# Tail of the MoE phase: earlier loading and adding of the scattered rows, earlier sample residual, and a per-tile final normalisation

A Trainium2 kernel in raw Bass, reviewed for correctness before it was run.

## The reference

~~~python
import jax, jax.numpy as jnp
from jax import lax
import numpy as np
D_MODEL = 1024
BATCH = 1
SEQ = 256
DEPTH = 1
DEC_BATCH = 8
DEC_SEQ = 1
PAST_LEN = 2048
PAGE_SIZE = 128
POOL_WIDTH = 1024
POOL_WINDOWS = (2, 4, 8, 16)
POOL_GROUPS = len(POOL_WINDOWS)
POOL_GROUP_WIDTH = POOL_WIDTH // POOL_GROUPS
POOL_BUF = max(POOL_WINDOWS) - 1
RET_HEADS = 4
RET_QK_DIM = D_MODEL // RET_HEADS
RET_V_DIM = 2 * D_MODEL // RET_HEADS
RET_QK_WIDTH = RET_HEADS * RET_QK_DIM
RET_V_WIDTH = RET_HEADS * RET_V_DIM
RET_CHUNK = 128
ROPE_BASE = 10000.0
IN_SIZES = (POOL_WIDTH, RET_QK_WIDTH, RET_QK_WIDTH, RET_V_WIDTH, RET_V_WIDTH, D_MODEL, D_MODEL)
IN_WIDTH = sum(IN_SIZES)
IN_SPLITS = tuple(int(s) for s in np.cumsum(IN_SIZES)[:-1])
N_EXPERTS = 32
TOP_K = 4
D_EXPERT = D_MODEL
SWIGLU_LIMIT = 7.0
SWIGLU_ALPHA = 1.702
N_MOD = 6
EPS = 1e-6
kernel_name = "pool_retention_moe_adaln_decode_step"
def rmsnorm(x, g=None):
    xf = x.astype(jnp.float32)
    y = xf * lax.rsqrt(jnp.mean(xf * xf, axis=-1, keepdims=True) + EPS)
    if g is not None:
        y = y * g.astype(jnp.float32)
    return y.astype(x.dtype)
def retention_log_decay():
    return jnp.log(1.0 - jnp.power(2.0, -5.0 - jnp.arange(RET_HEADS, dtype=jnp.float32)))
def rotary(x, pos):
    half = x.shape[-1] // 2
    inv = jnp.power(ROPE_BASE, -jnp.arange(half, dtype=jnp.float32) / half)
    ang = pos.astype(jnp.float32)[:, None] * inv[None, :]
    cos, sin = jnp.cos(ang), jnp.sin(ang)
    x1, x2 = x[..., :half], x[..., half:]
    return jnp.concatenate([x1 * cos - x2 * sin, x2 * cos + x1 * sin], axis=-1)
def pool_mixer(u, buf, pos0, w_pool, pool_scale):
    T = u.shape[1]
    L = POOL_BUF
    ext = jnp.concatenate([buf.astype(jnp.float32), u.astype(jnp.float32)], axis=1)
    cs = jnp.concatenate([jnp.zeros_like(ext[:, :1]), jnp.cumsum(ext, axis=1)], axis=1)
    end = cs[:, L + 1:L + 1 + T]
    pos = pos0 + jnp.arange(T, dtype=jnp.int32)
    outs = []
    for gi, w in enumerate(POOL_WINDOWS):
        sl = slice(gi * POOL_GROUP_WIDTH, (gi + 1) * POOL_GROUP_WIDTH)
        start = cs[:, L + 1 - w:L + 1 - w + T, sl]
        cnt = jnp.minimum(w, pos + 1).astype(jnp.float32)[None, :, None]
        pooled = (end[..., sl] - start) / cnt - ext[:, L:, sl]
        outs.append(jnp.einsum('btc,cd->btd', pooled, w_pool[gi].astype(jnp.float32)))
    y = jnp.concatenate(outs, axis=-1) * pool_scale.astype(jnp.float32)
    new_buf = ext[:, -L:]
    return y.astype(u.dtype), new_buf
def retention_block(q, k, v, S, log_gamma):
    C = q.shape[2]
    i = jnp.arange(C, dtype=jnp.float32)
    diff = i[:, None] - i[None, :]
    lg = log_gamma[:, None, None]
    decay = jnp.where(diff[None] >= 0, jnp.exp(lg * jnp.maximum(diff, 0.0)[None]), 0.0)
    scores = jnp.einsum('bhid,bhjd->bhij', q, k) * decay[None]
    q_dec = q * jnp.exp(log_gamma[:, None] * (i + 1.0)[None])[None, :, :, None]
    o = jnp.einsum('bhij,bhjv->bhiv', scores, v) + jnp.einsum('bhid,bhdv->bhiv', q_dec, S)
    k_dec = k * jnp.exp(log_gamma[:, None] * (C - 1.0 - i)[None])[None, :, :, None]
    S_new = jnp.exp(log_gamma * C)[None, :, None, None] * S + jnp.einsum('bhjd,bhjv->bhdv', k_dec, v)
    return o, S_new
def retention(q, k, v, S0, log_gamma):
    B, H, T, _ = q.shape
    C = RET_CHUNK if T % RET_CHUNK == 0 else T
    NC = T // C
    def to_chunks(a):
        return jnp.moveaxis(a.reshape(B, H, NC, C, a.shape[-1]), 2, 0)
    def step(S, qkv):
        qc, kc, vc = qkv
        o, S = retention_block(qc, kc, vc, S, log_gamma)
        return S, o
    S, o = lax.scan(step, S0, (to_chunks(q), to_chunks(k), to_chunks(v)))
    o = jnp.moveaxis(o, 0, 2).reshape(B, H, T, -1)
    return o, S
def token_mixer(h, pool_buf, ret_state, pos0, w_in, w_pool, pool_scale, w_up_pool, w_up_ret, w_out):
    B, T, _ = h.shape
    proj = h @ w_in
    u, q, k, v, g_ret, g_a, g_b = jnp.split(proj, IN_SPLITS, axis=-1)
    y_a, new_buf = pool_mixer(u, pool_buf, pos0, w_pool, pool_scale)
    pos = pos0 + jnp.arange(T, dtype=jnp.int32)
    def heads(a, d):
        return jnp.transpose(a.astype(jnp.float32).reshape(B, T, RET_HEADS, d), (0, 2, 1, 3))
    qh = rotary(heads(q, RET_QK_DIM), pos)
    kh = rotary(heads(k, RET_QK_DIM), pos) * (RET_QK_DIM ** -0.5)
    vh = heads(v, RET_V_DIM)
    o, S_new = retention(qh, kh, vh, ret_state.astype(jnp.float32), retention_log_decay())
    o = rmsnorm(o)
    o = jnp.transpose(o, (0, 2, 1, 3)).reshape(B, T, RET_V_WIDTH)
    y_b = (jax.nn.silu(g_ret.astype(jnp.float32)) * o).astype(h.dtype)
    merged = jax.nn.sigmoid(g_a) * (y_a @ w_up_pool) + jax.nn.sigmoid(g_b) * (y_b @ w_up_ret)
    return merged @ w_out, new_buf, S_new
def moe(h, w_router, b_router, w_expert_in, b_expert_in, w_expert_out, b_expert_out):
    B, T, D = h.shape
    xf = h.reshape(B * T, D)
    logits = (xf @ w_router + b_router).astype(jnp.float32)
    top_val, top_idx = lax.top_k(logits, TOP_K)
    top_w = jax.nn.softmax(top_val, axis=-1)
    comb = jnp.sum(jax.nn.one_hot(top_idx, N_EXPERTS, dtype=jnp.float32) * top_w[..., None], axis=1)
    y = jnp.zeros((B * T, D), jnp.float32)
    for e in range(N_EXPERTS):
        hh = (xf @ w_expert_in[e] + b_expert_in[e]).astype(jnp.float32)
        gate = jnp.minimum(hh[:, :D_EXPERT], SWIGLU_LIMIT)
        lin = jnp.clip(hh[:, D_EXPERT:], -SWIGLU_LIMIT, SWIGLU_LIMIT)
        act = ((lin + 1.0) * gate * jax.nn.sigmoid(SWIGLU_ALPHA * gate)).astype(h.dtype)
        y = y + comb[:, e:e + 1] * (act @ w_expert_out[e] + b_expert_out[e]).astype(jnp.float32)
    return y.astype(h.dtype).reshape(B, T, D)
def layer(x, c, pool_buf, ret_state, pos0, w_ada, b_ada, norm1_g, w_in, w_pool, pool_scale,
          w_up_pool, w_up_ret, w_out, norm2_g, w_router, b_router,
          w_expert_in, b_expert_in, w_expert_out, b_expert_out):
    mod = jax.nn.silu(c) @ w_ada + b_ada
    sh1, sc1, gt1, sh2, sc2, gt2 = jnp.split(mod[:, None, :], N_MOD, axis=-1)
    h = rmsnorm(x, norm1_g) * (1.0 + sc1) + sh1
    mix, new_buf, new_state = token_mixer(h, pool_buf, ret_state, pos0, w_in, w_pool, pool_scale,
                                          w_up_pool, w_up_ret, w_out)
    x = x + gt1 * mix
    h = rmsnorm(x, norm2_g) * (1.0 + sc2) + sh2
    x = x + gt2 * moe(h, w_router, b_router, w_expert_in, b_expert_in, w_expert_out, b_expert_out)
    return x, new_buf, new_state
def setup_inputs(seed: int = 0) -> dict:
    key = jax.random.key(seed)
    ks = jax.random.split(key, 24)
    f32 = jnp.float32
    D, E, F = D_MODEL, N_EXPERTS, D_EXPERT
    def nrm(k, shape, scale):
        return jax.random.normal(k, shape, f32) * scale
    return {
        "x_prompt": nrm(ks[0], (BATCH, SEQ, D), 1.0),
        "x_sample": nrm(ks[1], (DEC_BATCH, DEC_SEQ, D), 1.0),
        "c_prompt": nrm(ks[2], (BATCH, D), 1.0),
        "c_sample": nrm(ks[3], (DEC_BATCH, D), 1.0),
        "state_pool": nrm(ks[4], (DEPTH, DEC_BATCH, POOL_BUF, POOL_WIDTH), 1.0),
        "state_ret": nrm(ks[5], (DEPTH, DEC_BATCH, RET_HEADS, RET_QK_DIM, RET_V_DIM), 1.0),
        "w_ada": nrm(ks[6], (DEPTH, D, N_MOD * D), 0.5 * D ** -0.5),
        "b_ada": nrm(ks[7], (DEPTH, N_MOD * D), 0.02),
        "norm1_g": 1.0 + nrm(ks[8], (DEPTH, D), 0.1),
        "w_in": nrm(ks[9], (DEPTH, D, IN_WIDTH), D ** -0.5),
        "w_pool": nrm(ks[10], (DEPTH, POOL_GROUPS, POOL_GROUP_WIDTH, POOL_GROUP_WIDTH), POOL_GROUP_WIDTH ** -0.5),
        "pool_scale": 1.0 + nrm(ks[11], (DEPTH, POOL_WIDTH), 0.1),
        "w_up_pool": nrm(ks[12], (DEPTH, POOL_WIDTH, D), POOL_WIDTH ** -0.5),
        "w_up_ret": nrm(ks[13], (DEPTH, RET_V_WIDTH, D), RET_V_WIDTH ** -0.5),
        "w_out": nrm(ks[14], (DEPTH, D, D), D ** -0.5),
        "norm2_g": 1.0 + nrm(ks[15], (DEPTH, D), 0.1),
        "w_router": nrm(ks[16], (DEPTH, D, E), D ** -0.5),
        "b_router": nrm(ks[17], (DEPTH, E), 0.01),
        "w_expert_in": nrm(ks[18], (DEPTH, E, D, 2 * F), D ** -0.5),
        "b_expert_in": nrm(ks[19], (DEPTH, E, 2 * F), 0.01),
        "w_expert_out": nrm(ks[20], (DEPTH, E, F, D), F ** -0.5),
        "b_expert_out": nrm(ks[21], (DEPTH, E, D), 0.01),
        "final_norm_g": 1.0 + nrm(ks[22], (D,), 0.1),
    }
def reference(x_prompt, x_sample, c_prompt, c_sample, state_pool, state_ret,
              w_ada, b_ada, norm1_g, w_in, w_pool, pool_scale, w_up_pool, w_up_ret, w_out,
              norm2_g, w_router, b_router, w_expert_in, b_expert_in, w_expert_out, b_expert_out,
              final_norm_g):
    xp, xs = x_prompt, x_sample
    pool_p, ret_p, pool_s, ret_s = [], [], [], []
    for l in range(DEPTH):
        weights = (w_ada[l], b_ada[l], norm1_g[l], w_in[l], w_pool[l], pool_scale[l],
                   w_up_pool[l], w_up_ret[l], w_out[l], norm2_g[l], w_router[l], b_router[l],
                   w_expert_in[l], b_expert_in[l], w_expert_out[l], b_expert_out[l])
        buf0 = jnp.zeros((xp.shape[0], POOL_BUF, POOL_WIDTH), jnp.float32)
        S0 = jnp.zeros((xp.shape[0], RET_HEADS, RET_QK_DIM, RET_V_DIM), jnp.float32)
        xp, nb_p, ns_p = layer(xp, c_prompt, buf0, S0, 0, *weights)
        xs, nb_s, ns_s = layer(xs, c_sample, state_pool[l], state_ret[l], PAST_LEN, *weights)
        pool_p.append(nb_p.astype(x_prompt.dtype))
        ret_p.append(ns_p.astype(x_prompt.dtype))
        pool_s.append(nb_s.astype(state_pool.dtype))
        ret_s.append(ns_s.astype(state_ret.dtype))
    y_prompt = rmsnorm(xp, final_norm_g)
    y_sample = rmsnorm(xs, final_norm_g)
    new_pool_prompt = jnp.stack(pool_p, axis=0)
    new_ret_prompt = jnp.stack(ret_p, axis=0)
    new_pool_sample = jnp.stack(pool_s, axis=0)
    new_ret_sample = jnp.stack(ret_s, axis=0)
    return (y_prompt, y_sample, new_pool_prompt, new_ret_prompt, new_pool_sample, new_ret_sample)
_drawn_inputs = setup_inputs
def setup_inputs(seed=0):
    import zlib
    import numpy as np
    out = dict(_drawn_inputs(seed))
    spreads = {}
    factors = {'pool_scale': 2.763, 'b_router': 7.716, 'b_expert_in': 29.991, 'b_expert_out': 36.611}
    for name, (base, spread) in spreads.items():
        noise = np.random.default_rng([zlib.crc32(name.encode()), seed]).standard_normal(out[name].shape)
        drawn = base * np.exp(spread * noise) if base else spread * noise
        out[name] = __import__('jax').numpy.asarray(drawn.astype(out[name].dtype))
    for name, factor in factors.items():
        out[name] = (out[name] * factor).astype(out[name].dtype)
    return out
~~~

## The kernel before

This version passed the check below.

Parts that the change does not touch are left out, as marked.

~~~python
from contextlib import ExitStack
import numpy as np
import concourse.bass as bass
from concourse import mybir
F32 = mybir.dt.float32
F32R = mybir.dt.float32r
BF16 = mybir.dt.bfloat16
U32 = mybir.dt.uint32
I32 = mybir.dt.int32
ALU = mybir.AluOpType
ACT = mybir.ActivationFunctionType
AX = mybir.AxisListType.X
P = 128
D = 1024
KC = D // P
TP, TS = 256, 8
T = TP + TS
NB = 1 + TS
COL = 512
HEADS, QK, VD = 4, 256, 512
IN_W = 9 * D
NCH = IN_W // P
U0, Q0, K0, V0, G0, GA0, GB0 = 0, 8, 16, 24, 40, 56, 64
WINDOWS = (2, 4, 8, 16)
BUF = 15
E = 32
TOPK = 4
LIMIT, ALPHA, EPS = 7.0, 1.702, 1e-6
PAST = 2048
GROUP = 32
ADA_CHUNKS = 12
ADA_FIRST = 4
ADA_TURNED = (7, 4, 7)
IN_BLOCKS = IN_W // COL
IN_ORDER = (0, 1, 4, 5, 2, 3, 6, 7, 8, 9, 10, 11, 12, 13, 14, 15, 16, 17)
PLAIN = 10
STATE_AT = [(11, 2), (11, 3)] + [(p, j) for p in range(12, 16) for j in range(3)] + [(16, 0), (16, 1)]
HEADS_AT = {(9, 3): (0,), (10, 1): (1, 2), (10, 2): (3,), (10, 3): (4,), (11, 0): (5, 6), (11, 1): (7,)}
SCORES_AT = {(9, 2): 0, (9, 3): 1, (10, 2): 2, (10, 3): 3}
SPOTS = 4
EARLY_STATES = 6
V_TURNED = (4, 7, 5, 6)
RING = 3
PAD = 16
EXT = PAD + TP
POOL_GW = D // len(WINDOWS)
SKIP = 4096.0
SLOTS = 32
SIDES = P // SLOTS
QUARTER = D // SIDES
OVERS = 8
ITEMS = E + T * TOPK // SLOTS
SLOT_STEPS = 2
DUES, BASES = 264, 384
ACC = 4
FED_OUT, FED_SAMPLES, FED_ROWS, FED_ALL = (2, 7, 10), (3, 8), 6, 11
BEGIN_AT = 24
SUM_ROWS, SUM_SAMPLES, SUM_ALL = 5, (2, 4, 6), 7
CHUNKS = 6
GAMMA = [float(np.exp(np.log(np.float32(1) - np.float32(2) ** np.float32(-5 - h)))) for h in range(HEADS)]
TILES = [(0, P), (P, P), (TP, TS)]
CONST = {}
_at = 0
for _name, _w in [("ident", P), ("iota", P), ("selc", T), ("iota3", 3 * E), ("slotval", 3), ("over", 8), ("eye96", 36),
                  ("ones", P), ("upper", P), ("align", 1), ("cos", T), ("sin", T), ("decay", HEADS * TP), ("kdecay", 2 * HEADS),
                  ("sel", TS * P), ("eye8", TS * TS), ("cntinv", 4 * TP),
                  ("slot", P), ("skip", 1)]:
    CONST[_name] = (_at, _w)
    _at += _w
CONST_W = _at
EARLY_W = CONST["ones"][0] + P
def constant_table():
    t = np.zeros((P, CONST_W), np.float32)
    def put(name, a):
        a = np.asarray(a, np.float32).reshape(a.shape[0], -1)
        t[:a.shape[0], CONST[name][0]:CONST[name][0] + a.shape[1]] = a
    pos = np.concatenate([np.arange(TP), np.full(TS, PAST)]).astype(np.float32)
    inv = np.power(np.float32(10000.0), -np.arange(P, dtype=np.float32) / np.float32(P)).astype(np.float32)
    ang = (inv[:, None] * pos[None, :]).astype(np.float32)
    put("cos", np.cos(ang))
    put("sin", np.sin(ang))
    lg = np.log(1.0 - 2.0 ** (-5.0 - np.arange(HEADS)))
    j, i = np.arange(P)[:, None], np.arange(TP)[None, :]
    put("decay", np.stack([np.where(i >= j, np.exp(g * np.maximum(i - j, 0)), 0.0) for g in lg], 1))
    put("kdecay", np.stack([np.exp(g * (TP - 1 - (np.arange(P) + P * a))) for a in range(2) for g in lg], 1))
    put("ident", np.eye(P))
    put("upper", np.triu(np.ones((P, P)), 1))
    put("ones", np.ones((P, P)))
    put("sel", np.repeat((np.arange(96)[:, None] % GROUP == np.arange(TS)[None, :])[:, :, None], P, 2))
    put("eye8", np.tile(np.eye(TS).reshape(1, -1), (P, 1)))
    put("iota", np.tile(np.arange(P), (P, 1)))
    put("cntinv", np.tile(np.stack([1.0 / np.minimum(w, np.arange(TP) + 1) for w in WINDOWS]).reshape(1, -1), (P, 1)))
# ... lines 93 to 96 left out
    put("over", np.tile(SLOTS * np.arange(1, OVERS + 1), (P, 1)))
    put("slot", np.tile(np.arange(P) % SLOTS, (P, 1)))
    put("skip", np.full((P, 1), SKIP))
    put("eye96", np.tile(np.eye(E), (3, 1)))
    return t
def trunk_kernel(nc, x_prompt, x_sample, c_prompt, c_sample, state_pool, state_ret, w_ada, b_ada, norm1_g, w_in,
# ... lines 103 to 105 left out
    moe_rows = nc.dram_tensor("moe_rows", (T, D), F32, kind="Internal").ap()
    kept_rows = nc.dram_tensor("kept_rows", (2, NB, D), F32, kind="Internal").ap()
    ctx = ExitStack()
    with ctx:
# ... lines 110 to 213 left out
        top[0] = v_at + 14848
        gate_side = new("gate_side", [P, QUARTER])
        last_i = new("last_i", [P, 1], I32)
        gate_sample = new("gate_sample", [SIDES * TS, QUARTER])
        out_rows = new("out_rows", [P, QUARTER])
        gated = new("gated", [P, QUARTER])
        slot_rows = new("slot_rows", [P, TP])
        slot_samples = new("slot_samples", [P, SIDES * TS])
        sample_sum = new("sample_sum", [SIDES * TS, QUARTER])
        slot_f = new("slot_f", [P, 1])
        zero_h = new("zero_h", [P, COL], BF16)
        gate_all = new("gate_all", [P, D])
        assert top[0] <= v_at + 27136
        top[0] = v_at + 27136
        sample_rows = new("sample_rows", [SIDES * TS, QUARTER])
        top[0] = v_at + 27136 + size([NB, D])
        late_at = top[0]
# ... lines 231 to 252 left out
        bias_out = new("bias_out", [96, SLOTS], BF16)
        upper_h = new("upper_h", [P, P], BF16)
        ones_h = new("ones_h", [P, P], BF16)
        mask_h = new("mask_h", [P, 3, E], BF16)
        sh_q = new("sh_q", [P, QUARTER])
        assert top[0] <= nc.sbuf_usable_end, (top[0], nc.sbuf_usable_end)
        ct_at = dead_at - 4 * CONST["ones"][0]
        kdec_late = at("kdec_late", [P, 2, QK], ct_at + 4 * CONST["cos"][0])
        v_late = at("v_late", [P, 2, VD], ct_at + 4 * CONST["cntinv"][0])
        late_stage = at("late_stage", [P, 2, VD], late_at)
        b_full = at("b_full", [96, 2 * D], v_at + 16384)
        b_full_out = at("b_full_out", [96, D], work + (G0 + 16) * T * 4)
        b_part = at("b_part", [96, D], work + G0 * T * 4)
        b_half = at("b_half", [96, D], work + G0 * T * 4 + size([96, D]), BF16)
        y_out = [at(f"y_out{t}", [P, D], ring_at + 4096 * t) for t in range(3)]
        y_in = [at(f"y_in{t}", [P, D], rows_at + 4096 * t) for t in range(2)]
        y_sq = [at(f"y_sq{t}", [P, D], ring_at + 12288 + 4096 * t) for t in range(3)]
        ps = ctx.enter_context(nc.psum_tensor("ps", [P, 8, 512], F32))
        def const(name, rows=P):
            a, w = CONST[name]
            return ct[0:rows, a:a + w]
        ident = const("ident")
        ones = const("ones")
        def over(ap, n):
            return ap.unsqueeze(1).broadcast_to([ap.shape[0], n, ap.shape[1]])
        def each(ap, n):
            return ap.unsqueeze(2).broadcast_to([ap.shape[0], ap.shape[1], n])
        def summed(t):
            return ps[:, ACC:ACC + SIDES, t * QUARTER:(t + 1) * QUARTER] if t < 2 else ps[0:TS, 0:2, :]
        def cut_rows(ap, t):
            return ap.rearrange("p (b n) -> p b n", b=SIDES if t < 2 else 2)
        def sem(name):
            return ctx.enter_context(nc.semaphore(name))
# ... lines 286 to 470 left out
        def _(pe):
# ... lines 472 to 566 left out
            def retained(h, half):
# ... lines 568 to 573 left out
                for c in (2 * half, 2 * half + 1):
# ... lines 575 to 580 left out
                    nc.tensor.matmul(ps[:, 5 + n % 2, P:TP], v1, scoresT[:, h % 2, TP:TP + P],
                                     start=False, stop=True, skip_group_check=True).then_inc(o_ready, 1)
                n = 2 * h + half
                if n >= EARLY_STATES:
# ... lines 585 to 590 left out
            def spread(n):
# ... lines 592 to 599 left out
                nc.tensor.matmul(ps[:, 4 + n % 2, :], sel_split[:, b * P:(b + 1) * P], v_split[:, h * VD:(h + 1) * VD],
                                 start=True, stop=True).then_inc(v_spread, 1)
            def state_rows(b):
                if b == 0:
# ... lines 604 to 627 left out
            def squares_summed(h):
# ... lines 629 to 631 left out
                pe.wait_ge(o_added, h + 1)
                nc.tensor.matmul(ps[:, 4 + h, 0:T], ones, o_sq[h % 2][:, 0, :], start=True, stop=True).then_inc(o_summed, 1)
            def between(p, j):
                if (p, j) == (10, 2):
# ... lines 636 to 789 left out
            COUNTS, ENDS, END = 0, 1, 1 + E
# ... lines 791 to 801 left out
            def ends_counted():
                pe.wait_ge(items_summed, 1)
                for last, table in ((False, "upper"), (True, "ident")):
                    nc.tensor.matmul(ps[:, 6, ENDS:ENDS + E], item_nb[:], const(table, E)[:, 0:E], start=not last, stop=last)
                for last, table in ((False, "upper"), (True, "ident")):
                    mm = nc.tensor.matmul(ps[0:E, 6, END:END + 1], const(table, E)[:, 0:E], item_nb[:, 0:1], start=not last, stop=last)
                mm.then_inc(counted, 1)
            def items_due():
                pe.wait_ge(dues_ready, 1)
                nc.tensor.matmul(ps[:, 1, DUES:DUES + ITEMS + 1], ones[0:E], item_due[:], start=True, stop=True)
                nc.tensor.matmul(ps[:, 1, BASES:BASES + ITEMS + 1], item_nb[:], item_due[:], start=True, stop=True).then_inc(dues_summed, 1)
            def sums_begun():
                for g in range(SIDES):
                    nc.tensor.matmul(ps[:, ACC + g, :], zero_h[:, 0:P], zero_h[:], start=True, stop=False)
                    for t in range(2):
                        for k in range(2):
                            nc.tensor.matmul(ps[:, ACC + g, t * QUARTER + k * P:t * QUARTER + (k + 1) * P], xT[:, 2 * g + k, t * P:(t + 1) * P], ident, start=False, stop=False)
            def rows_added():
                pe.wait_ge(sum_fed, FED_ROWS)
                for t in range(2):
                    for g in range(SIDES):
                        nc.tensor.matmul(ps[:, ACC + g, t * QUARTER:(t + 1) * QUARTER], ident, y_in[t][:, g * QUARTER:(g + 1) * QUARTER], start=False, stop=False)
            def combine(i):
                pe.wait_ge(sum_fed, FED_OUT[i])
                for t in range(2):
                    for g in range(SIDES):
                        slots = slice(SLOTS * g, SLOTS * (g + 1))
                        mm = nc.tensor.matmul(ps[:, ACC + g, t * QUARTER:(t + 1) * QUARTER], slot_rows[slots, t * P:(t + 1) * P], gated[slots], start=False, stop=(i == 2 and t == 1))
                mm.then_inc(combined, 1)
                nc.tensor.matmul(ps[0:SIDES * TS, 2, QUARTER:2 * QUARTER], slot_samples[:], out_rows[:], start=True, stop=True).then_inc(combined, 1)
            def gather(q, first=False):
                pe.wait_ge(picked_ready, 3 * q + 3)
                for t, (t0, n) in enumerate(TILES):
                    if first and t < 2:
                        pe.wait_ge(rows_ready, 2 * t + 2)
                    elif first:
                        pe.wait_ge(last_rows_ready, 2)
                    for g in range(SIDES):
                        mm = nc.tensor.matmul(side(1, g)[:, 0:QUARTER], picked[0:n, t, 0:SLOTS], rows[0:n, t, g * QUARTER:(g + 1) * QUARTER],
                                              start=(t == 0), stop=(t == 2))
                mm.then_inc(xg_ready, 1)
            def pick(q, e):
                pe.wait_ge(picked_ready, 3 * q + 3)
                for t in range(3):
                    values = slot_v[:, t, 0, :] if e is None else slot_v[:, t, bass.ds(e, 1), :].rearrange("p a b -> p (a b)")
                    mm = nc.tensor.matmul(ps[:, 1, QUARTER:QUARTER + 2], picked[:, t, :], values, start=(t == 0), stop=(t == 2))
                mm.then_inc(slots_ready, 1)
            def turn_gathered(q):
# ... lines 850 to 855 left out
            def biases(q):
                pe.wait_ge(bias_sel_ready, q + 1)
                pe.wait_ge(hidden_taken, 2 * q + 2)
                for g in range(SIDES):
                    nc.tensor.matmul(side(0, g), bias_sel[:], bsplit[:, g * COL:(g + 1) * COL], start=True, stop=False)
            def hidden(j, e):
                pe.wait_ge(moe_loaded[j], e * 16 + 16)
                w = moe_ring[j][:].rearrange("p k n -> p (k n)").rearrange("p (a n) -> p a n", a=2)
                for a in range(2):
                    for g in range(SIDES):
                        mm = nc.tensor.matmul(side(0, g), xgT[:, a, j * SLOTS:(j + 1) * SLOTS], w[:, a, g * COL:(g + 1) * COL],
                                              start=False, stop=(j == 3 and a == 1))
                mm.then_inc(chunk_used[j], 1)
            def turn_hidden(q):
                pe.wait_ge(act_ready, q + 1)
                pe.sem_inc(paced, 1)
                for a in range(4):
                    mm = turn(ps[:, 3, 2 * P + 2 * SLOTS * a:2 * P + 2 * SLOTS * (a + 1)], act[:].rearrange("s (p a) -> s a p", a=4)[:, a, :])
                mm.then_inc(act_turned, 1)
            def outward(q, e):
                pe.wait_ge(out_bias_ready, q + 1)
                pe.wait_ge(eo_taken, q + 1)
                for g in range(SIDES):
                    nc.tensor.matmul(side(2, g)[:, 0:QUARTER], bias_out[:], bsplit_out[:, g * QUARTER:(g + 1) * QUARTER], start=True, stop=False)
                pe.wait_ge(act_taken, q + 1)
                for h in range(2):
                    pe.wait_ge(moe_loaded[4 + h], e * 16 + 16)
                    w = moe_ring[4 + h][:].rearrange("p k n -> p (k n)").rearrange("p (a n) -> p a n", a=4)
                    for a in range(4):
                        for g in range(SIDES):
                            mm = nc.tensor.matmul(side(2, g)[:, 0:QUARTER], actT[:, a, h * SLOTS:(h + 1) * SLOTS], w[:, a, g * QUARTER:(g + 1) * QUARTER],
                                                  start=False, stop=(h == 1 and a == 3))
                    mm.then_inc(chunk_used[4 + h], 1)
            pe.wait_ge(state_taken, 2 * HEADS)
            biases(0)
            gather(0, True)
            ends_counted()
            turn_gathered(0)
# ... lines 894 to 901 left out
            second = pe.value_load(item_i[0:1, 1:2], min_val=0, max_val=E - 1)
            pe.wait_ge(slots_taken, SLOT_STEPS)
            pick(1, second)
            gather(1)
            hidden(3, 0)
            turn_gathered(1)
            def item(q, kept=False):
                before = pe.value_load(item_i[0:1, bass.ds(q - 1, 1)], min_val=0, max_val=E - 1)
                e = pe.value_load(item_i[0:1, bass.ds(q, 1)], min_val=0, max_val=E - 1)
# ... lines 911 to 920 left out
                if kept:
                    combine(0)
                turn_gathered(q + 1)
                pe.wait_ge(slots_taken, SLOT_STEPS * q + SLOT_STEPS)
                pick(q + 1, after)
            with pe.Fori(1, BEGIN_AT) as q:
                item(q)
            sums_begun()
            with pe.Fori(BEGIN_AT, prev) as q:
                item(q)
            item(prev, True)
            last = pe.value_load(item_i[0:1, bass.ds(prev + 1, 1)], min_val=0, max_val=E - 1)
            before = pe.value_load(item_i[0:1, bass.ds(prev, 1)], min_val=0, max_val=E - 1)
            biases(prev + 1)
            pe.wait_ge(xgT_ready, prev + 2)
            hidden(0, last)
            turn_hidden(prev)
            hidden(1, last)
            pe.wait_ge(sum_fed, FED_SAMPLES[0])
            outward(prev, before)
            hidden(2, last)
            hidden(3, last)
            rows_added()
            combine(1)
            turn_hidden(prev + 1)
            pe.wait_ge(sum_fed, FED_SAMPLES[1])
            outward(prev + 1, last)
            pe.wait_ge(hidden_taken, 2 * prev + 6)
            pe.sem_inc(paced, 1)
            for h in range(2):
                nc.tensor.matmul(ps[0:TS, h, :], zero_h[:, 0:TS], zero_h[:], start=True, stop=False)
            for k in range(KC):
                nc.tensor.matmul(ps[0:TS, k // 4, (k % 4) * P:(k % 4 + 1) * P], xT[:, k, TP:T], ident, start=False, stop=False)
            combine(2)
            pe.wait_ge(sum_fed, FED_ALL)
            for g in range(SIDES):
                mm = nc.tensor.matmul(ps[0:TS, g // 2, (g % 2) * QUARTER:(g % 2 + 1) * QUARTER], ident[0:SIDES * TS, TS * g:TS * (g + 1)], sample_sum[:], start=False, stop=(g % 2 == 1))
            mm.then_inc(combined, 1)
        @block.scalar
        def _(act_e):
            def load(dst, src, ready):
                act_e.dma_start(dst, src).then_inc(ready, 16)
            load(ct[:, 0:EARLY_W], consts[:, 0:EARLY_W], const_in)
            load(rows72[0:48], b_ada[0].rearrange("(a p) -> a p", p=P), vec_in)
            load(rows72[48:56], norm1_g[0].rearrange("(a p) -> a p", p=P), vec_in)
            load(rows72[56:64], norm2_g[0].rearrange("(a p) -> a p", p=P), vec_in)
            load(rows72[64:72], pool_scale[0].rearrange("(a p) -> a p", p=P), vec_in)
            load(spool[:], state_pool[0].rearrange("b t d -> (b t) d"), spool_in)
            act_e.wait_ge(c_in, 32)
            nc.scalar.activation(csil[:], crow[:], ACT.Silu).then_inc(c_silu, 1)
            for k in range(KC):
                act_e.wait_ge(x_turned, k + 1)
                nc.scalar.copy(xT[:, k, :], ps[:, k % 4, 0:T]).then_inc(x_copied, 1)
            def squares(base):
                for k in range(KC):
                    if k >= 2:
                        act_e.wait_ge(sq_summed, base + k - 1)
                    nc.scalar.activation(sq[:, k % 2, :], xT[:, k, :], ACT.Square).then_inc(sq_ready, 1)
                act_e.wait_ge(var_ready, 1)
                nc.scalar.activation(rstd[:], rstd[:], ACT.Sqrt).then_inc(std_ready, 1)
# ... lines 981 to 1078 left out
            for k in range(KC):
                act_e.wait_ge(x1_ready, k + 1)
                if k >= 2:
                    act_e.wait_ge(xs_used, k - 1)
                nc.scalar.activation(xs[:, k, 0:TP], xT[:, k, 0:TP], ACT.Copy, scale=scale2[:, k, 0:1]).then_inc(xs_ready, 1)
                nc.scalar.activation(sq[:, k % 2, :], xT[:, k, :], ACT.Square).then_inc(sq_ready, 1)
            act_e.wait_ge(var_ready, 3)
            nc.scalar.activation(rstd3[:], rstd3[:], ACT.Sqrt).then_inc(std_ready, 1)
# ... lines 1087 to 1097 left out
            def take_gathered(q):
                act_e.wait_ge(xg_turned, q + 1)
                nc.scalar.copy(xgT[:].rearrange("p a s -> p (a s)"), ps[:, 3, 0:2 * P]).then_inc(xgT_ready, 1)
            def squash(q, last=False):
                act_e.wait_ge(chunk_used[3], q + 1)
                nc.scalar.copy(lin[:], ps[2 * SLOTS:P, 0, :]).then_inc(lin_ready, 1)
# ... lines 1104 to 1112 left out
            def take_outward(q):
                act_e.wait_ge(chunk_used[5], q + 1)
                act_e.wait_ge(rows_free, q + 1)
                act_e.wait_ge(slots_taken, SLOT_STEPS * q + SLOT_STEPS)
                for g in range(SIDES):
                    side = slice(SLOTS * g, SLOTS * (g + 1))
                    mv = nc.scalar.activation(ostage[:, g * QUARTER:(g + 1) * QUARTER], ps[side, 2, 0:QUARTER], ACT.Copy, scale=slots_w[side, bass.ds(q, 1)])
                mv.then_inc(eo_taken, 1)
            take_gathered(0)
            def take_scaled(q):
                act_e.wait_ge(chunk_used[5], q + 1)
                act_e.wait_ge(slots_taken, SLOT_STEPS * q + SLOT_STEPS)
                nc.scalar.activation(out_rows[:], ps[:, 2, 0:QUARTER], ACT.Copy, scale=slots_w[:, bass.ds(q, 1)]).then_inc(eo_taken, 1)
            act_e.wait_ge(moe_cleared, 32)
            act_e.wait_ge(routes_ready, 1)
# ... lines 1128 to 1135 left out
            squash(prev)
            take_hidden(prev)
            take_scaled(prev)
            squash(prev + 1, True)
            take_hidden(prev + 1)
            take_scaled(prev + 1)
            def square_rows(t):
                n = TILES[t][1]
                act_e.wait_ge(combined, SUM_ROWS if t < 2 else SUM_ALL)
                nc.scalar.activation(cut_rows(y_sq[t][0:n], t), summed(t), ACT.Square, accum_out=small[0:n, 2 + t:3 + t]).then_inc(y_squared, 1)
            def take_root(t):
                act_e.wait_ge(var_ready, 4 + t)
                nc.scalar.activation(small[:, 5 + t:6 + t], small[:, 5 + t:6 + t], ACT.Sqrt).then_inc(std_ready, 1)
            act_e.wait_ge(std_ready, 3)
            nc.scalar.activation(rstd3[:], rstd3[:], ACT.Sqrt).then_inc(std_ready, 1)
            square_rows(0)
            square_rows(1)
            take_root(0)
            square_rows(2)
            take_root(1)
            take_root(2)
        @block.vector
        def _(dve):
            done = [0]
            def step(ins):
                done[0] += 1
                ins.then_inc(dve_step, 1)
                dve.wait_ge(dve_step, done[0])
            tt, ts, stt, cp = nc.vector.tensor_tensor, nc.vector.tensor_scalar, nc.vector.scalar_tensor_tensor, nc.vector.tensor_copy
            step(nc.vector.memset(cT[:], 0.0))
            dve.wait_ge(c_turned, 1)
            cp(cT[:, :, 0:NB], ps[:, 7, 0:KC * NB].rearrange("p (k n) -> p k n", n=NB)).then_inc(c_copied, 1)
            dve.wait_ge(vec_turned, 1)
            cp(vecT[:], ps[:, 6, 0:72]).then_inc(vec_copied, 1)
            def norm(h, base):
                dve.wait_ge(sq_summed, base + KC)
                ts(rstd[:], ps[:, 6, 0:T], 1.0 / D, EPS, ALU.mult, ALU.add).then_inc(var_ready, 1)
                dve.wait_ge(std_ready, 1)
                step(nc.vector.reciprocal(rstd[:], rstd[:]))
                step(tt(h[:], xT[:], over(rstd[:], KC), ALU.mult))
            def modulate_samples(h, scale, shift0):
                step(tt(h[:, :, TP:T], h[:, :, TP:T], scale[:, :, 1:NB], ALU.mult))
# ... lines 1178 to 1205 left out
            def rotate(first, scale):
                v = projT[:, first:first + KC, :].rearrange("p (h c) t -> p h c t", c=2)
                x1, x2 = v[:, :, 0, :], v[:, :, 1, :]
                cos, sin = over(const("cos"), HEADS), over(const("sin"), HEADS)
                stt(rot_a[:], x2, scale, sin, ALU.mult, ALU.mult).then_inc(dve_step, 1)
                stt(rot_b[:], x1, scale, sin, ALU.mult, ALU.mult).then_inc(dve_step, 1)
                done[0] += 2
                dve.wait_ge(dve_step, done[0])
                stt(x1, x1, scale, cos, ALU.mult, ALU.mult).then_inc(dve_step, 1)
                stt(x2, x2, scale, cos, ALU.mult, ALU.mult).then_inc(dve_step, 1)
                done[0] += 2
                dve.wait_ge(dve_step, done[0])
# ... lines 1218 to 1364 left out
            for n in range(KC):
# ... lines 1366 to 1369 left out
                step(stt(xT[:, n, 0:TP], ps[:, 4 + n % 2, 0:TP], modT[:, 16 + n, 0:1], xT[:, n, 0:TP], ALU.mult, ALU.add))
                tt(xT[:, n, TP:T], xT[:, n, TP:T], up_a[:, 0:TS], ALU.add).then_inc(x1_ready, 1)
                dve.wait_ge(x1_ready, n + 1)
                tt(xs[:, n, TP:T], xT[:, n, TP:T], scale2[:, n, 1:NB], ALU.mult).then_inc(xs_sample, 1)
            dve.wait_ge(xs_used, KC)
            cp(lt[:, 0:T], ps[0:2 * E, 6, 0:T]).then_inc(lt_ready, 1)
# ... lines 1376 to 1409 left out
            dve.sem_inc(items_summed, 1)
            dve.wait_ge(xg_ready, 1)
            tt(xg[:], ps[:, 1, 0:QUARTER], sh_q[:], ALU.add).then_inc(xg_taken, 1)
            dve.wait_ge(counted, 2)
            step(ts(item_due[:], const("iota", E)[:, 0:ITEMS + 1], ps[0:E, 6, 1 + E:2 + E], None, ALU.is_ge))
# ... lines 1415 to 1438 left out
            def take_slots(q, at_q):
                dve.wait_ge(slots_ready, q + 1)
                ts(slots_u[:, at_q], ps[:, 1, QUARTER:QUARTER + 1], const("skip"), None, ALU.add).then_inc(slots_taken, 1)
                cp(slots_w[:, at_q], ps[:, 1, QUARTER + 1:QUARTER + 2]).then_inc(slots_taken, 1)
            def take_gathered(q):
                dve.wait_ge(xg_ready, q + 1)
                tt(xg[:], ps[:, 1, 0:QUARTER], sh_q[:], ALU.add).then_inc(xg_taken, 1)
            def make_act(q):
                dve.wait_ge(chunk_used[3], q + 1)
# ... lines 1448 to 1465 left out
            def spread_slots(q):
                step(cp(slot_f[:], slots_u[:, bass.ds(q, 1)]))
                for g in range(SIDES):
                    side = slice(SLOTS * g, SLOTS * (g + 1))
                    ts(slot_samples[side, TS * g:TS * (g + 1)], const("iota")[side, 0:TS], float(TP), slot_f[side], ALU.add, ALU.is_equal)
                ts(slot_rows[:, 0:P], const("iota"), slot_f[:], None, ALU.is_equal)
                ts(slot_rows[:, P:TP], const("iota"), float(P), slot_f[:], ALU.add, ALU.is_equal).then_inc(sum_fed, 1)
            def gate_outward(q):
                dve.wait_ge(eo_taken, q + 2)
                tt(gated[:], out_rows[:], gate_side[:], ALU.mult).then_inc(sum_fed, 1)
            def add_samples(i):
                dve.wait_ge(combined, SUM_SAMPLES[i])
                step(tt(sample_sum[:], sample_sum[:], ps[0:SIDES * TS, 2, QUARTER:2 * QUARTER], ALU.add))
            last = dve.value_load(item_i[0:1, bass.ds(prev + 1, 1)], min_val=0, max_val=E - 1)
            dve.wait_ge(slots_ready, prev + 1)
            choose(prev + 1, last)
            step(nc.vector.memset(slot_samples[:], 0.0))
            step(nc.vector.memset(sample_sum[:], 0.0))
            step(nc.vector.memset(small[:, 2:5], 0.0))
            spread_slots(prev - 1)
            take_gathered(prev + 1)
            dve.wait_ge(gates_in, 16 * 2 * SIDES)
            gate_outward(prev - 1)
            make_act(prev)
            take_slots(prev + 1, bass.ds(prev + 1, 1))
            add_samples(0)
            dve.sem_inc(sum_fed, 1)
            spread_slots(prev)
            dve.wait_ge(late_in, 32)
            dve.wait_ge(rows_in, 16 * (2 + SIDES))
            for t in range(2):
                tt(y_in[t][:], y_in[t][:], gate_all[:], ALU.mult).then_inc(sum_fed, 1)
            gate_outward(prev)
            make_act(prev + 1)
            step(tt(sample_sum[:], sample_sum[:], sample_rows[:], ALU.add))
            add_samples(1)
            dve.sem_inc(sum_fed, 1)
            spread_slots(prev + 1)
            gate_outward(prev + 1)
            def variance(t):
                dve.wait_ge(y_squared, t + 1)
                ts(small[:, 5 + t:6 + t], small[:, 2 + t:3 + t], 1.0 / D, EPS, ALU.mult, ALU.add).then_inc(var_ready, 1)
            def finish_rows(t):
                n = TILES[t][1]
                dve.wait_ge(std_ready, 5 + t)
                step(nc.vector.reciprocal(small[:, 5 + t:6 + t], small[:, 5 + t:6 + t]))
                stt(cut_rows(y_out[t][0:n], t), summed(t), small[0:n, 5 + t:6 + t], cut_rows(g_final[0:n], t), ALU.mult, ALU.mult).then_inc(y_ready, 1)
            add_samples(2)
            tt(sample_sum[:], sample_sum[:], gate_sample[:], ALU.mult).then_inc(sum_fed, 1)
            variance(0)
            variance(1)
            finish_rows(0)
            finish_rows(1)
            variance(2)
            finish_rows(2)
        @block.gpsimd
        def _(pool):
            done = [0]
            def step(ins):
                done[0] += 1
                ins.then_inc(pool_step, 1)
                pool.wait_ge(pool_step, done[0])
            tt, ts, cp = nc.gpsimd.tensor_tensor, nc.gpsimd.tensor_scalar, nc.gpsimd.tensor_copy
            pool.wait_ge(h_ready, KC)
            pool.dma_start(ct[:, EARLY_W:CONST_W], consts[:, EARLY_W:CONST_W]).then_inc(late_const, 16)
            for g in range(8):
                pool.dma_start(b_rows[g // 4][GROUP * (g % 4):GROUP * (g % 4 + 1)],
                               b_ada[:, 2 * D + g * COL:2 * D + (g + 1) * COL].broadcast_to([GROUP, COL])).then_inc(rows_biased, 16)
            pool.wait_ge(pool_turned, 2)
            step(nc.gpsimd.memset(ext[:, :, 0:PAD], 0.0))
# ... lines 1536 to 1572 left out
            for g in range(SIDES):
                pool.dma_start(sh_q[SLOTS * g:SLOTS * (g + 1)], kept_rows[0, 0:1, g * QUARTER:(g + 1) * QUARTER].broadcast_to([SLOTS, QUARTER])).then_inc(rows_back, 16)
            pool.dma_start(sh_sample[:], kept_rows[0, 1:NB]).then_inc(rows_back, 16)
            pool.wait_ge(o_normed, 1)
# ... lines 1577 to 1595 left out
            for i in range(2):
                pool.dma_start(moe_rows.rearrange("t n -> (t n)").rearrange("(p i n) -> p i n", p=96, i=2)[:, i, :], b_full[:, 0:11 * P]).then_inc(moe_cleared, 16)
            pool.wait_ge(moe_cleared, 32)
            pool.sem_inc(rows_free, 1)
# ... lines 1600 to 1606 left out
            pool.dma_start(gate_all[:], kept_rows[1, 0:1].broadcast_to([P, D])).then_inc(late_in, 16)
            for g in range(SIDES):
                cols = slice(g * QUARTER, (g + 1) * QUARTER)
                pool.dma_start(gate_side[SLOTS * g:SLOTS * (g + 1)], kept_rows[1, 0:1, cols].broadcast_to([SLOTS, QUARTER])).then_inc(gates_in, 16)
                pool.dma_start(gate_sample[TS * g:TS * (g + 1)], kept_rows[1, 1:NB, cols]).then_inc(gates_in, 16)
            prev = pool.value_load(last_i[0:1, 0:1], min_val=E - 2, max_val=ITEMS - 2)
            def bias_column(dst, e, ready):
                column = const("eye96", 96)[:, bass.ds(e, 1)]
                cp(dst[:], column.broadcast_to([96, SLOTS])).then_inc(ready, 1)
            def scatter(q, here):
                pool.wait_ge(eo_taken, q + 2)
                pool.sem_inc(paced, 1)
                cp(slot_u[:], slots_u[:, bass.ds(q, 1)]).then_inc(slot_u_ready, 1)
                bias_column(bias_out, here, out_bias_ready)
                pool.wait_ge(slot_u_ready, q + 1)
                pool.sem_inc(paced, 1)
                pool.indirect_dma_start(out=moe_rows, out_offset=bass.IndirectOffsetOnAxis(ap=slot_u[0:SLOTS, 0:1], axis=0),
                                        in_=ostage[:], in_offset=None,
                                        bounds_check=T - 1, oob_is_err=False, compute_op=ALU.add).then_inc(eo_stored, 16)
                pool.wait_ge(eo_stored, q * 16 + 16)
                pool.sem_inc(rows_free, 1)
            second = pool.value_load(item_i[0:1, 1:2], min_val=0, max_val=E - 1)
            pool.wait_ge(chunk_used[0], 1)
            pool.sem_inc(paced, 1)
            bias_column(bias_sel, second, bias_sel_ready)
            with pool.Fori(1, prev) as q:
                here = pool.value_load(item_i[0:1, bass.ds(q, 1)], min_val=0, max_val=E - 1)
                after = pool.value_load(item_i[0:1, bass.ds(q + 1, 1)], min_val=0, max_val=E - 1)
                pool.wait_ge(chunk_used[0], q + 1)
                pool.sem_inc(paced, 1)
                bias_column(bias_sel, after, bias_sel_ready)
                scatter(q - 1, here)
            before = pool.value_load(item_i[0:1, bass.ds(prev, 1)], min_val=0, max_val=E - 1)
            last = pool.value_load(item_i[0:1, bass.ds(prev + 1, 1)], min_val=0, max_val=E - 1)
            pool.wait_ge(chunk_used[0], prev + 1)
            pool.sem_inc(paced, 1)
            bias_column(bias_sel, last, bias_sel_ready)
            pool.wait_ge(eo_taken, prev + 1)
            pool.sem_inc(paced, 1)
            bias_column(bias_out, before, out_bias_ready)
            pool.wait_ge(xg_ready, prev + 2)
            pool.sem_inc(paced, 1)
            for t in range(2):
                pool.dma_start(y_in[t][:], moe_rows[t * P:(t + 1) * P]).then_inc(rows_in, 16)
            for g in range(SIDES):
                pool.dma_start(sample_rows[TS * g:TS * (g + 1)], moe_rows[TP:T, g * QUARTER:(g + 1) * QUARTER]).then_inc(rows_in, 16)
            pool.wait_ge(eo_taken, prev + 2)
            pool.sem_inc(paced, 1)
            bias_column(bias_out, last, out_bias_ready)
_INS = ["x_prompt", "x_sample", "c_prompt", "c_sample", "state_pool", "state_ret", "w_ada", "b_ada", "norm1_g", "w_in",
        "w_pool", "pool_scale", "w_up_pool", "w_up_ret", "w_out", "norm2_g", "w_router", "b_router", "w_expert_in",
        "b_expert_in", "w_expert_out", "b_expert_out", "final_norm_g"]
_OUTS = [(1, TP, D), (TS, 1, D), (1, 1, BUF, D), (1, 1, HEADS, QK, VD), (1, TS, BUF, D), (1, TS, HEADS, QK, VD)]
def kernel(**inputs):
    import numpy as _np
    import concourse.bacc as _bacc
    from concourse import mybir as _mybir
    from concourse.bass_utils import run_bass_kernel_spmd as _run
    nc = _bacc.Bacc("TRN2", target_bir_lowering=False, num_devices=1)
    arrays, args = {}, []
    for name, a in [(n, inputs[n]) for n in _INS] + [("consts", constant_table())]:
        a = _np.ascontiguousarray(a)
        arrays[f"in_{name}_dram"] = a
        args.append(nc.dram_tensor(f"in_{name}_dram", a.shape, _mybir.dt.from_np(a.dtype), kind="ExternalInput").ap())
    for i, shape in enumerate(_OUTS):
        args.append(nc.dram_tensor(f"out_{i}_dram", shape, F32, kind="ExternalOutput").ap())
# ... lines 1673 to 1676 left out
~~~

## The change

The change shortens the end of the kernel by moving work out of the last dependency chain. The accumulated MoE rows load into a dead part of the constant table as soon as the last scatter has landed, so they no longer wait for the last gather to release `rows`. Each row tile is added to the PSUM sum separately, and the sample residual is split into two halves so that one half runs between the last hidden chunks. The final RMS norm then runs tile by tile, so the first output tile can be finished and stored sooner.

~~~diff
--- before.py
+++ after.py
@@ -52,9 +52,9 @@
 ITEMS = E + T * TOPK // SLOTS
 SLOT_STEPS = 2
 DUES, BASES = 264, 384
 ACC = 4
-FED_OUT, FED_SAMPLES, FED_ROWS, FED_ALL = (2, 7, 10), (3, 8), 6, 11
+FED_OUT, FED_SAMPLES, FED_ROWS, FED_ALL = (2, 7, 10), (3, 8), (5, 6), 11
 BEGIN_AT = 24
 SUM_ROWS, SUM_SAMPLES, SUM_ALL = 5, (2, 4, 6), 7
 CHUNKS = 6
 GAMMA = [float(np.exp(np.log(np.float32(1) - np.float32(2) ** np.float32(-5 - h)))) for h in range(HEADS)]
@@ -264,9 +264,9 @@
         b_full_out = at("b_full_out", [96, D], work + (G0 + 16) * T * 4)
         b_part = at("b_part", [96, D], work + G0 * T * 4)
         b_half = at("b_half", [96, D], work + G0 * T * 4 + size([96, D]), BF16)
         y_out = [at(f"y_out{t}", [P, D], ring_at + 4096 * t) for t in range(3)]
-        y_in = [at(f"y_in{t}", [P, D], rows_at + 4096 * t) for t in range(2)]
+        y_in = [at(f"y_in{t}", [P, D], ct_at + 4 * CONST["cos"][0] + 4096 * t) for t in range(2)]
         y_sq = [at(f"y_sq{t}", [P, D], ring_at + 12288 + 4096 * t) for t in range(3)]
         ps = ctx.enter_context(nc.psum_tensor("ps", [P, 8, 512], F32))
         def const(name, rows=P):
             a, w = CONST[name]
@@ -815,21 +815,24 @@
                     nc.tensor.matmul(ps[:, ACC + g, :], zero_h[:, 0:P], zero_h[:], start=True, stop=False)
                     for t in range(2):
                         for k in range(2):
                             nc.tensor.matmul(ps[:, ACC + g, t * QUARTER + k * P:t * QUARTER + (k + 1) * P], xT[:, 2 * g + k, t * P:(t + 1) * P], ident, start=False, stop=False)
-            def rows_added():
-                pe.wait_ge(sum_fed, FED_ROWS)
-                for t in range(2):
-                    for g in range(SIDES):
-                        nc.tensor.matmul(ps[:, ACC + g, t * QUARTER:(t + 1) * QUARTER], ident, y_in[t][:, g * QUARTER:(g + 1) * QUARTER], start=False, stop=False)
+            def rows_added(t):
+                pe.wait_ge(sum_fed, FED_ROWS[t])
+                for g in range(SIDES):
+                    nc.tensor.matmul(ps[:, ACC + g, t * QUARTER:(t + 1) * QUARTER], ident, y_in[t][:, g * QUARTER:(g + 1) * QUARTER], start=False, stop=False)
             def combine(i):
                 pe.wait_ge(sum_fed, FED_OUT[i])
                 for t in range(2):
                     for g in range(SIDES):
                         slots = slice(SLOTS * g, SLOTS * (g + 1))
                         mm = nc.tensor.matmul(ps[:, ACC + g, t * QUARTER:(t + 1) * QUARTER], slot_rows[slots, t * P:(t + 1) * P], gated[slots], start=False, stop=(i == 2 and t == 1))
                 mm.then_inc(combined, 1)
                 nc.tensor.matmul(ps[0:SIDES * TS, 2, QUARTER:2 * QUARTER], slot_samples[:], out_rows[:], start=True, stop=True).then_inc(combined, 1)
+            def residual(h):
+                nc.tensor.matmul(ps[0:TS, h, :], zero_h[:, 0:TS], zero_h[:], start=True, stop=False)
+                for k in range(4 * h, 4 * h + 4):
+                    nc.tensor.matmul(ps[0:TS, h, (k % 4) * P:(k % 4 + 1) * P], xT[:, k, TP:T], ident, start=False, stop=False)
             def gather(q, first=False):
                 pe.wait_ge(picked_ready, 3 * q + 3)
                 for t, (t0, n) in enumerate(TILES):
                     if first and t < 2:
@@ -938,21 +941,22 @@
             hidden(1, last)
             pe.wait_ge(sum_fed, FED_SAMPLES[0])
             outward(prev, before)
             hidden(2, last)
+            rows_added(0)
+            pe.wait_ge(slots_taken, SLOT_STEPS * prev + 2 * SLOT_STEPS)
+            pe.sem_inc(paced, 1)
+            residual(1)
             hidden(3, last)
-            rows_added()
             combine(1)
+            rows_added(1)
             turn_hidden(prev + 1)
             pe.wait_ge(sum_fed, FED_SAMPLES[1])
             outward(prev + 1, last)
+            combine(2)
             pe.wait_ge(hidden_taken, 2 * prev + 6)
             pe.sem_inc(paced, 1)
-            for h in range(2):
-                nc.tensor.matmul(ps[0:TS, h, :], zero_h[:, 0:TS], zero_h[:], start=True, stop=False)
-            for k in range(KC):
-                nc.tensor.matmul(ps[0:TS, k // 4, (k % 4) * P:(k % 4 + 1) * P], xT[:, k, TP:T], ident, start=False, stop=False)
-            combine(2)
+            residual(0)
             pe.wait_ge(sum_fed, FED_ALL)
             for g in range(SIDES):
                 mm = nc.tensor.matmul(ps[0:TS, g // 2, (g % 2) * QUARTER:(g % 2 + 1) * QUARTER], ident[0:SIDES * TS, TS * g:TS * (g + 1)], sample_sum[:], start=False, stop=(g % 2 == 1))
             mm.then_inc(combined, 1)
@@ -1147,14 +1151,11 @@
                 act_e.wait_ge(var_ready, 4 + t)
                 nc.scalar.activation(small[:, 5 + t:6 + t], small[:, 5 + t:6 + t], ACT.Sqrt).then_inc(std_ready, 1)
             act_e.wait_ge(std_ready, 3)
             nc.scalar.activation(rstd3[:], rstd3[:], ACT.Sqrt).then_inc(std_ready, 1)
-            square_rows(0)
-            square_rows(1)
-            take_root(0)
-            square_rows(2)
-            take_root(1)
-            take_root(2)
+            for t in range(3):
+                square_rows(t)
+                take_root(t)
         @block.vector
         def _(dve):
             done = [0]
             def step(ins):
@@ -1491,13 +1492,14 @@
             add_samples(0)
             dve.sem_inc(sum_fed, 1)
             spread_slots(prev)
             dve.wait_ge(late_in, 32)
-            dve.wait_ge(rows_in, 16 * (2 + SIDES))
+            dve.wait_ge(rows_in, 16 * 2)
             for t in range(2):
                 tt(y_in[t][:], y_in[t][:], gate_all[:], ALU.mult).then_inc(sum_fed, 1)
             gate_outward(prev)
             make_act(prev + 1)
+            dve.wait_ge(gates_in, 16 * 3 * SIDES)
             step(tt(sample_sum[:], sample_sum[:], sample_rows[:], ALU.add))
             add_samples(1)
             dve.sem_inc(sum_fed, 1)
             spread_slots(prev + 1)
@@ -1511,14 +1513,11 @@
                 step(nc.vector.reciprocal(small[:, 5 + t:6 + t], small[:, 5 + t:6 + t]))
                 stt(cut_rows(y_out[t][0:n], t), summed(t), small[0:n, 5 + t:6 + t], cut_rows(g_final[0:n], t), ALU.mult, ALU.mult).then_inc(y_ready, 1)
             add_samples(2)
             tt(sample_sum[:], sample_sum[:], gate_sample[:], ALU.mult).then_inc(sum_fed, 1)
-            variance(0)
-            variance(1)
-            finish_rows(0)
-            finish_rows(1)
-            variance(2)
-            finish_rows(2)
+            for t in range(3):
+                variance(t)
+                finish_rows(t)
         @block.gpsimd
         def _(pool):
             done = [0]
             def step(ins):
@@ -1635,22 +1634,21 @@
                 pool.wait_ge(chunk_used[0], q + 1)
                 pool.sem_inc(paced, 1)
                 bias_column(bias_sel, after, bias_sel_ready)
                 scatter(q - 1, here)
+            for t in range(2):
+                pool.dma_start(y_in[t][:], moe_rows[t * P:(t + 1) * P]).then_inc(rows_in, 16)
             before = pool.value_load(item_i[0:1, bass.ds(prev, 1)], min_val=0, max_val=E - 1)
             last = pool.value_load(item_i[0:1, bass.ds(prev + 1, 1)], min_val=0, max_val=E - 1)
             pool.wait_ge(chunk_used[0], prev + 1)
             pool.sem_inc(paced, 1)
             bias_column(bias_sel, last, bias_sel_ready)
             pool.wait_ge(eo_taken, prev + 1)
             pool.sem_inc(paced, 1)
             bias_column(bias_out, before, out_bias_ready)
-            pool.wait_ge(xg_ready, prev + 2)
-            pool.sem_inc(paced, 1)
-            for t in range(2):
-                pool.dma_start(y_in[t][:], moe_rows[t * P:(t + 1) * P]).then_inc(rows_in, 16)
+            pool.wait_ge(gates_in, 16 * 2 * SIDES)
             for g in range(SIDES):
-                pool.dma_start(sample_rows[TS * g:TS * (g + 1)], moe_rows[TP:T, g * QUARTER:(g + 1) * QUARTER]).then_inc(rows_in, 16)
+                pool.dma_start(sample_rows[TS * g:TS * (g + 1)], moe_rows[TP:T, g * QUARTER:(g + 1) * QUARTER]).then_inc(gates_in, 16)
             pool.wait_ge(eo_taken, prev + 2)
             pool.sem_inc(paced, 1)
             bias_column(bias_out, last, out_bias_ready)
 _INS = ["x_prompt", "x_sample", "c_prompt", "c_sample", "state_pool", "state_ret", "w_ada", "b_ada", "norm1_g", "w_in",
~~~

## The check

The check is the build for the chip, then a run in the instruction-level simulator with its race detector on. The run must end, and the outputs must be finite and agree with the reference within bounds. The ways it can end:

A. it passes
B. a data race: two accesses to the same memory (SBUF, PSUM or DRAM) that nothing orders, a PSUM bank conflict among them
C. a semaphore race: a wait that different increments can meet, or an increment or clear that is not ordered with a wait and can change what the wait sees
D. deadlock or hang: instructions wait on each other for ever, whether the build finds the cycle, the simulator stops, or the run times out
E. NaN or inf turns up in an output or on the way
F. wrong values: finite, but they differ from the reference by more than the check allows
G. a read of memory that was never written or still holds another tile's data, or an access out of bounds
H. the build refuses the kernel: no space, an operand or instruction that the hardware rules do not allow, or a check of the builder such as low-precision accumulation
I. the chip stops the program with an error

## The review, before the run

**`sum_fed`.** In DVE order the values are: spread 1, gate 2, samples 3, spread 4, `y_in` 5 and 6, gate 7, samples 8, spread 9, gate 10, final 11. `FED_ROWS` (5, 6), `FED_OUT` (2, 7, 10), `FED_SAMPLES` (3, 8) and `FED_ALL` 11 all match.

**Deadlock.** `rows_added(0)` now waits for 5 before `hidden(3, last)`. DVE reaches 5 through `make_act(prev)`, `add_samples(0)` and the row DMAs, none of which needs that chunk. `combine(1)` needs `take_scaled(prev)`, which needs only `outward(prev)`. No cycle.

**DMA semaphores.** `rows_in` now counts two DMAs, and the wait is `16 * 2`. `gates_in` gets eight DMAs, then four more. Pool waits for 128 before issuing the four, so DVE's wait for 128 can mean only the first eight. Its later wait for `16 * 3 * SIDES` = 192 is exact.

**`moe_rows`.** The loop ends with `scatter(prev - 2)`, which waits on `eo_stored`. The last three items go through `combine`. The earlier load reads finished data.

**New `y_in` address.** `cos` starts at float 920, so two tiles cover 920 to 2968: `cos`, `sin`, `decay`, `kdecay`, part of `sel`, and `kdec_late`. `v_late` (from 3568), `slot` and `skip` lie beyond. The visible MoE code reads none of the covered constants, and Pool has synchronised with PE and ACT through `chunk_used[0]` and `eo_taken`. Hidden allocations leave a little doubt.

**`residual(1)`.** It overwrites bank 1, partitions 0–7. The last DVE reads there are `take_gathered(prev + 1)` and `take_slots(prev + 1)`. The total of `slots_taken` is 2(prev + 2) = 2·prev + 4, exactly the new wait. `hidden(3)` uses bank 0. `residual(0)` keeps its `hidden_taken` wait.

**`combine(2)` before `residual(0)`.** `sum_fed` 10 implies that ACT has read bank 2. It is still the last writer of the ACC banks. `combined` still reaches 5, 6 and 7 in that order.

**Norm semaphores.** `var_ready` 4 + t and `std_ready` 5 + t still count correctly. `small` columns are distinct and cleared first.

**Final normalisation in PSUM: the least trusted place.** `summed(0)` is columns 0–255 of banks 4–7, and `summed(1)` is columns 256–511 of the same banks. Both use all 128 partitions, so they share every bank and quadrant.

Before, ACT ran `square_rows(0)`, `square_rows(1)`, then `take_root(0)`. DVE's `finish_rows(0)` waits for `std_ready` 5, which that root gives, so both ACT reads of banks 4–7 had finished before DVE read there. `square_rows(2)`, which could run beside `finish_rows`, reads banks 0 and 1.

Now ACT runs `square_rows(0)`, `take_root(0)`, `square_rows(1)`. The root raises `std_ready` to 5. ACT then starts `square_rows(1)`, whose wait for `combined` 5 is already met. DVE takes one small reciprocal and runs the `stt` over `summed(0)`. Both engines read banks 4–7 with no order between them. `finish_rows(1)` waits for `std_ready` 6, which is too late to protect the first pair.

The columns differ and both are reads, so this is not a byte-level hazard. The Trainium skill's page "PSUM — Partial Sum Buffer" nevertheless says that a ScalarE read and a VectorE read of one bank and quadrant at the same time collide, even at disjoint columns. The kernel elsewhere keeps such pairs apart: the `FED_SAMPLES` waits hold `outward` back from bank 2 while DVE reads other columns. The remaining doubt is whether the race detector reports a pair of reads.

**Numerics.** Only the order of the fp32 additions changes.

Chances: A 26%, B 64%, C 2%, D 2%, E 1%, F 2%, G 1%, H 1%, I 1%.

Forecast: B

## The result

The version failed with a data race.

~~~text
PsumBankConflict: PSUM bank conflict (core 0): DVE READ(ps) and the earlier Activation READ(ps) both use PSUM bank 4, partitions 0-31, and nothing orders them: the earlier instruction is Activation instruction #616 and engine DVE is only synchronized with Activation instructions through #615. Two engines may not access one 2048-byte PSUM bank within the same 32-partition quadrant at the same time, reads included and whether or not their bytes overlap (here partitions 0-127 on Activation and 0-127 on DVE): the bank is one single-ported RAM per partition and the hardware does not arbitrate. On trn2 the NEFF runs to completion and NRT reports TRAINIUM_NC_ERROR_TYPE_PSUM_COLLISION (NRT_EXEC_COMPLETED_WITH_ERR, code 1004), a colliding read can return corrupted data and a colliding Activation or DVE write is mostly dropped; measured for every pairing of a PE write, an Activation read or write and a DVE read or write in one block, clean across quadrants and across banks. Order the two with a semaphore wait, or put them on different banks. (neuron-cc's scheduler fences such pairs, in a pass concourse does not run; Tile serializes the accesses to each PSUM bank.)
Prior Instruction I-4202 : ACT Activation wait:S[combined]>=5 out=[dt.float32@y_sq1_180_set:[[1024, 128], [1, 1024]], dt.float32@small_160_set+3:[[16, 128], [1, 1]]] in=[dt.float32@ps_set+2304:[[4096, 128], [512, 4], [1, 256]], 0, 1, 0] func=ActivationFunctionType.Square  update:S[y_squared]++1
Current Instruction I-5016 : DVE TensorScalarPtr wait:S[dve_step]>=132 out=[dt.float32@y_out0_174_set:[[1024, 128], [1, 1024]]] in=[dt.float32@ps_set+2048:[[4096, 128], [512, 4], [1, 256]], dt.float32@small_160_set+5:[[16, 128], [1, 1]], dt.float32@g_final_140_set:[[1024, 128], [1, 1024]]] op0=AluOpType.mult reverse0=False op1=AluOpType.mult reverse1=False apply_transpose=False is_tensor_scalar_addr=False is_scalar_tensor_tensor=True is_tensor_tensor_scan=False negate_second_output=False  update:S[y_ready]++1
~~~

## The repair

A later version passed the same check. Against the failing version:

~~~diff
--- before.py
+++ after.py
@@ -1146,21 +1146,24 @@
             def square_rows(t):
                 n = TILES[t][1]
                 act_e.wait_ge(combined, SUM_ROWS if t < 2 else SUM_ALL)
                 nc.scalar.activation(cut_rows(y_sq[t][0:n], t), summed(t), ACT.Square, accum_out=small[0:n, 2 + t:3 + t]).then_inc(y_squared, 1)
             def take_root(t):
                 act_e.wait_ge(var_ready, 4 + t)
                 nc.scalar.activation(small[:, 5 + t:6 + t], small[:, 5 + t:6 + t], ACT.Sqrt).then_inc(std_ready, 1)
             act_e.wait_ge(std_ready, 3)
             nc.scalar.activation(rstd3[:], rstd3[:], ACT.Sqrt).then_inc(std_ready, 1)
-            for t in range(3):
-                square_rows(t)
-                take_root(t)
+            square_rows(0)
+            square_rows(1)
+            take_root(0)
+            take_root(1)
+            square_rows(2)
+            take_root(2)
         @block.vector
         def _(dve):
             done = [0]
             def step(ins):
                 done[0] += 1
                 ins.then_inc(dve_step, 1)
                 dve.wait_ge(dve_step, done[0])
             tt, ts, stt, cp = nc.vector.tensor_tensor, nc.vector.tensor_scalar, nc.vector.scalar_tensor_tensor, nc.vector.tensor_copy
             step(nc.vector.memset(cT[:], 0.0))
@@ -1508,21 +1511,24 @@
                 dve.wait_ge(y_squared, t + 1)
                 ts(small[:, 5 + t:6 + t], small[:, 2 + t:3 + t], 1.0 / D, EPS, ALU.mult, ALU.add).then_inc(var_ready, 1)
             def finish_rows(t):
                 n = TILES[t][1]
                 dve.wait_ge(std_ready, 5 + t)
                 step(nc.vector.reciprocal(small[:, 5 + t:6 + t], small[:, 5 + t:6 + t]))
                 stt(cut_rows(y_out[t][0:n], t), summed(t), small[0:n, 5 + t:6 + t], cut_rows(g_final[0:n], t), ALU.mult, ALU.mult).then_inc(y_ready, 1)
             add_samples(2)
             tt(sample_sum[:], sample_sum[:], gate_sample[:], ALU.mult).then_inc(sum_fed, 1)
-            for t in range(3):
-                variance(t)
-                finish_rows(t)
+            variance(0)
+            variance(1)
+            finish_rows(0)
+            finish_rows(1)
+            variance(2)
+            finish_rows(2)
         @block.gpsimd
         def _(pool):
             done = [0]
             def step(ins):
                 done[0] += 1
                 ins.then_inc(pool_step, 1)
                 pool.wait_ge(pool_step, done[0])
             tt, ts, cp = nc.gpsimd.tensor_tensor, nc.gpsimd.tensor_scalar, nc.gpsimd.tensor_copy
             pool.wait_ge(h_ready, KC)
~~~

## Which parts matter

Each of these was run through the same check:

- only the part of the repair at lines 1155 to 1157 (from `for t in range(3):`) of the failing version: passed the check
- only the part of the repair at lines 1517 to 1519 (from `for t in range(3):`) of the failing version: passed the check

## Why

**The fault.** It is the new order of the final normalisation. ACT now runs `square_rows(t)` then `take_root(t)` in a loop over three tiles, and DVE runs `variance(t)` then `finish_rows(t)` in a matching loop.

`summed(t)` for `t < 2` is `ps[:, ACC:ACC + SIDES, t * QUARTER:(t + 1) * QUARTER]`. With `ACC` = 4, `SIDES` = 4 and `QUARTER` = 256, tile 0 is columns 0–255 of banks 4–7 and tile 1 is columns 256–511 of the same banks. Both cover 128 partitions. The message agrees: a bank is 512 floats, so bank 4 starts at 2048. DVE reads from `ps_set+2048` and ACT reads from `ps_set+2304`.

**Order of events.**
1. ACT runs `square_rows(0)`, which raises `y_squared` to 1.
2. DVE's `variance(0)` raises `var_ready` to 4.
3. ACT's `take_root(0)` raises `std_ready` to 5.
4. ACT goes on to `square_rows(1)`. Its wait, `combined` at least 5, was already met for tile 0.
5. DVE, released by `std_ready` 5, takes a one-column reciprocal and issues the `stt` over `summed(0)`.

Steps 4 and 5 both read banks 4–7. The last ACT event that DVE has observed is `take_root(0)`. Counting back from the named prior instruction #616, which writes `y_sq1`, the root is #615. That is the instruction through which the message says DVE is synchronised. `variance(1)` would wait for `y_squared` 2, but in the loop it comes after `finish_rows(0)`.

**The repair.** It has two parts, and each passed the check alone.
- The ACT part puts `square_rows(1)` before `take_root(0)`. The `std_ready` 5 that `finish_rows(0)` waits for then comes from an instruction behind the second square, so it covers that read.
- The DVE part puts `variance(1)` before `finish_rows(0)`. DVE then waits for `y_squared` 2, the second square's own completion increment, before it reads banks 4–7.

Either one cures the conflict, because it adds a real semaphore order between the two reads. The full repair has both orders, as the version before the change had. The DVE guard is the more direct, since it waits on the conflicting instruction itself. The ACT guard also relies on a later ACT completion implying the earlier one, which the detector accepts.

The repair keeps `take_root(1)` ahead of `square_rows(2)`, as the failing version already had it; the version before the change had the two the other way round. That order plays no part in the conflict. `square_rows(2)` reads banks 0 and 1, apart from the banks that `finish_rows(0)` and `finish_rows(1)` read.

**What is cleared.** The repair leaves the rest of the change alone: the new `y_in` address, the split `rows_added`, the early `residual(1)`, `combine(2)` before `residual(0)`, and `sample_rows` counted on `gates_in`. All of it passed the check once the order was mended.

**Not settled.** No timing is shown, so the evidence does not say what the restored order costs or how often the two reads would overlap.

## On a chip

It can do harm on a chip where the two reads overlap: the Trainium skill's page "PSUM — Partial Sum Buffer" reports, as measured, that a ScalarE read and a VectorE read of one bank and quadrant at once raise `PSUM_COLLISION` (status 1004) even at disjoint columns, with readers mostly getting wrong data. The tool message names the same error and says that a colliding read can return corrupted data. How far the two reads would overlap in this kernel was not run on hardware.

## The review in hindsight

The forecast was right, and so was the cause. The deciding step was to turn `summed(0)` and `summed(1)` into bank numbers. Both came out as banks 4–7 on all partitions, and the review then asked which ACT instruction `std_ready` 5 now stands behind. Its sentence "Both engines read banks 4–7 with no order between them" names the pair in the tool message.

One point was incomplete. For the old version the review credited only the ACT order, by which `take_root(0)` came after `square_rows(1)`. The old DVE code held a second guard: `variance(1)`, with `dve.wait_ge(y_squared, t + 1)`, stood before `finish_rows(0)`. The diff shows the call `variance(1)` going from before `finish_rows(0)` to after it, and the run of the DVE part alone shows that this guard suffices by itself.

The stated doubt, "whether the race detector reports a pair of reads", is answered by the message: "reads included and whether or not their bytes overlap".

## What to carry to other kernels

When a change regroups a two-engine pipeline from phase by phase to tile by tile, list the PSUM banks and quadrants that each tile's view touches, because tiles in disjoint columns can share every bank. A wait that follows the last read in the old order may follow only the first read in the new one, so find again which instruction raises each awaited count. Two reads of one PSUM bank and quadrant from different engines need an order too. Check that the later reader waits, directly or through a chain of waits, on a count raised by the completion of the last conflicting read, or of a compute instruction behind it on that engine.
